# A change to a kernel

A Trainium2 kernel in Tile. Each change is traced through the code before it is run; then its result is given, and at the end why.

## The inputs

From the reference program:

~~~python
D_MODEL = 1024
BATCH = 1
SEQ = 2048
DEPTH = 1
MIX_WIDTH = D_MODEL
GLA_HEADS = 4
GLA_DK = 64
GLA_DV = 128
GLA_QK = GLA_HEADS * GLA_DK
GLA_V = GLA_HEADS * GLA_DV
GLA_GATE_RANK = 16
GLA_GATE_NORM = 16.0
HGRN_HEADS = 4
HGRN_DF = 128
HGRN_DV = 128
HGRN_F = HGRN_HEADS * HGRN_DF
HGRN_V = HGRN_HEADS * HGRN_DV
D_FF = 4 * D_MODEL
CHUNK = 64
EPS = 1e-6
IN_SPLITS = (GLA_QK, GLA_QK, GLA_V, GLA_V, GLA_GATE_RANK, HGRN_F, HGRN_F, HGRN_V, HGRN_V)
IN_COLS = sum(IN_SPLITS)
kernel_name = "hybrid_gla_hgrn2_sandwich_block"
_drawn_inputs = setup_inputs
def setup_inputs(seed: int = 0) -> dict:
    key = jax.random.key(seed)
    ks = jax.random.split(key, 16)
    f32 = jnp.float32
    def nrm(k, shape, fan_in):
        return jax.random.normal(k, shape, f32) * (fan_in ** -0.5)
    def gain(k, shape):
        return 1.0 + 0.02 * jax.random.normal(k, shape, f32)
    return {
        "x": jax.random.normal(ks[0], (BATCH, SEQ, D_MODEL), f32),
        "w_in": nrm(ks[1], (DEPTH, D_MODEL, IN_COLS), D_MODEL),
        "w_gk_up": nrm(ks[2], (DEPTH, GLA_GATE_RANK, GLA_QK), GLA_GATE_RANK),
        "b_gk": 0.02 * jax.random.normal(ks[3], (DEPTH, GLA_QK), f32),
        "gla_norm_w": gain(ks[4], (DEPTH, GLA_V)),
        "hgrn_norm_w": gain(ks[5], (DEPTH, HGRN_V)),
        "hgrn_lower_bounds": 0.01 * jax.random.normal(ks[6], (DEPTH + 1, HGRN_F), f32),
        "w_out": nrm(ks[7], (DEPTH, MIX_WIDTH, D_MODEL), MIX_WIDTH),
        "pre_mix_norm": gain(ks[8], (DEPTH, D_MODEL)),
        "post_mix_norm": gain(ks[9], (DEPTH, D_MODEL)),
        "pre_mlp_norm": gain(ks[10], (DEPTH, D_MODEL)),
        "post_mlp_norm": gain(ks[11], (DEPTH, D_MODEL)),
        "w_up": nrm(ks[12], (DEPTH, D_MODEL, D_FF), D_MODEL),
        "w_down": nrm(ks[13], (DEPTH, D_FF, D_MODEL), D_FF),
    }
def setup_inputs(seed=0):
    import zlib
    import numpy as np
    out = dict(_drawn_inputs(seed))
    spreads = {}
    factors = {'b_gk': 8.0,
     'gla_norm_w': 74.749,
     'hgrn_norm_w': 70.787,
     'hgrn_lower_bounds': 56.634,
     'post_mix_norm': 10.173,
     'pre_mlp_norm': 41.018,
     'post_mlp_norm': 58.079}
    for name, (base, spread) in spreads.items():
        noise = np.random.default_rng([zlib.crc32(name.encode()), seed]).standard_normal(out[name].shape)
        drawn = base * np.exp(spread * noise) if base else spread * noise
        out[name] = __import__('jax').numpy.asarray(drawn.astype(out[name].dtype))
    for name, factor in factors.items():
        out[name] = (out[name] * factor).astype(out[name].dtype)
    return out
~~~

## The kernel

This version passes the check below. Parts that the changes do not touch are left out, as marked.

~~~python
from contextlib import ExitStack
import numpy as np
import concourse.bass as bass
from concourse import mybir
F32 = mybir.dt.float32
F32R = mybir.dt.float32r
I32 = mybir.dt.int32
AF = mybir.ActivationFunctionType
ALU = mybir.AluOpType
AX = mybir.AxisListType
PSUM = bass.MemoryType.PSUM
DRAM = bass.MemoryType.DRAM
P = 128
T = 2048
D = 1024
KT = D // P
FF = 4096
TB = 512
NBLK = T // TB
NCH = TB // P
TM = 1024
GF = 2
NG = FF // P // GF
WM = 528
EPS = 1e-6
LIMIT = 64.0
# ... lines 27 to 65 stand in the diff
        if gain is None:
            nc.scalar.activation(hi, raw, AF.Copy)
            eng.tensor_sub(lo, raw, hi.bitcast(F32))
        else:
            nc.scalar.activation(hi, raw, AF.Copy, scale=gain)
            nc.vector.scalar_tensor_tensor(lo, raw, gain, hi.bitcast(F32), ALU.mult, ALU.subtract)
        return hi, lo
    def mm3(self, out, a, b, i, n):
        mm = self.nc.tensor.matmul
        mm(out, a[0], b[0], start=i == 0, stop=False)
        mm(out, a[0], b[1], start=False, stop=False)
        mm(out, a[1], b[0], start=False, stop=i == n - 1)
    def rstd(self, ss, width, n):
        nc = self.nc
        ms = self.t([P, n], "ms", bufs=4)
        nc.vector.tensor_scalar(ms, ss, 1.0 / width, EPS, ALU.mult, ALU.add)
        r = self.t([P, n], "rs", bufs=8)
        nc.gpsimd.tensor_tensor(r, ms, self.c["neghalf"][:, :n], ALU.pow)
        return r
    def sigmoid(self, out, z):
        nc = self.nc
# ... lines 87 to 120 stand in the diff
        nc.scalar.activation(e, e, AF.Exp)
        nc.vector.tensor_add(den, e[:, :, 0], e[:, :, 1])
        nc.vector.reciprocal(den, den)
        nc.vector.tensor_mul(self.lb, e[:, :, 0], den)
# ... lines 125 to 254 stand in the diff
        if self.exact:
            small = self.t([P, TB], "cti", I32, bufs=1)
            nc.vector.tensor_scalar(small, f, 2.0 ** -40, None, ALU.is_lt)
            gs = self.ct()
            nc.scalar.activation(gs, f, AF.Ln, scale=2.0 ** 64)
            nc.vector.tensor_scalar_add(gs, gs, -64.0 * float(np.log(2.0)))
            nc.vector.copy_predicated(g, small, gs)
        else:
# ... lines 263 to 268 stand in the diff
        for j in range(NCH):
            cols = slice(j * P, (j + 1) * P)
            nc.vector.tensor_tensor_scan(b[:, cols], c["ones"], g[:, cols], 0.0, ALU.mult, ALU.add)
        b3 = b.rearrange("p (c t) -> p c t", t=P)
        last = b3[:, :, P - 1]
        r = self.t([P, 2, NCH], "r", bufs=6)
        if not self.exact:
# ... lines 276 to 281 stand in the diff
            nc.vector.tensor_sub(f, b3[:, :, 0], mid)
            nc.vector.tensor_max(flag, flag, f)
# ... lines 284 to 297 stand in the diff
            mask = self.t([P, TB], "cti", I32, bufs=1)
            nc.sync.dma_start(mask, self.io["lmask"][l])
            if h:
                ql, kl = self.ct(), self.ct()
                nb = TB // (2 * h)
                bl, q3 = (z.rearrange("p (n w) -> p n w", w=2 * h) for z in (b, ql))
                nc.vector.tensor_sub(q3, bl, bl[:, :, h - 1:h].broadcast_to([P, nb, 2 * h]))
                nc.vector.tensor_scalar_max(kl, ql, 0.0)
                nc.vector.tensor_scalar_min(ql, ql, 0.0)
                nc.scalar.activation(ql, ql, AF.Exp, scale=scale)
                nc.scalar.activation(kl, kl, AF.Exp, scale=-scale)
# ... lines 309 to 312 left out
            for rows, pt in zip(heads, pts):
                self.scores(pt, ql, kl, rows, mask.rearrange("p (c t) -> p c t", t=P))
        nc.scalar.activation(r[:, 0, :], last, AF.Exp, scale=scale)
        e = self.ct()
        e3 = e.rearrange("p (c t) -> p c t", t=P)
        nc.vector.tensor_sub(e3, b3[:, :, P - 1:P].broadcast_to([P, NCH, P]), b3)
        nc.scalar.activation(e, e, AF.Exp, scale=scale)
# ... lines 320 to 326 stand in the diff
    def scores(self, pt, q, k, rows, mask):
        nc = self.nc
        sc = self.at()
        for j in range(NCH):
            a, m, e = j * P, j * P + 64, (j + 1) * P
            nc.tensor.matmul(sc[0:64, a:e], k[rows, a:m], q[rows, a:e], start=True, stop=True)
            nc.tensor.matmul(sc[64:P, m:e], k[rows, m:e], q[rows, m:e], start=True, stop=True)
# ... lines 334 to 347 stand in the diff
            if gla:
                for h in range(2):
                    rows = slice(64 * h, 64 * h + 64)
                    nc.tensor.matmul(U[rows, cols], kT[:, j * P + 64 * h:j * P + 64 * h + 64],
                                     v[:, j, h * P:(h + 1) * P], start=True, stop=True)
            else:
                nc.tensor.matmul(U[:, cols], kT[:, cols], v[:, j, i * P:(i + 1) * P], start=True, stop=True)
        S = self.S[si]
        St = self.ct()
        for j in range(NCH):
            cols = slice(j * P, (j + 1) * P)
            dst = St[:, (j + 1) * P:(j + 2) * P] if j < NCH - 1 else S
            if self.exact:
                if j == 0:
                    nc.vector.tensor_copy(St[:, cols], S)
                nc.vector.tensor_scalar_mul(dst, St[:, cols], r[:, 0, j:j + 1])
                nc.vector.tensor_add(dst, dst, U[:, cols])
            else:
                if j == 0:
                    nc.vector.tensor_scalar_mul(St[:, cols], S, r[:, 1, 0:1])
                nc.vector.tensor_add(dst, St[:, cols], U[:, cols])
                if j < NCH - 1:
                    nc.vector.tensor_scalar(dst, dst, r[:, 0, j:j + 1], r[:, 1, j + 1:j + 2], ALU.mult, ALU.mult)
# ... lines 371 to 517 stand in the diff
    nc.scalar.preload_act_table_set("natural_log_exp_and_others")
    with ExitStack() as ctx:
        ent = ctx.enter_context
        cp = ent(tc.tile_pool(name="consts", bufs=1))
        dp = ent(tc.tile_pool(name="scratch", bufs=1, space=DRAM))
        c = {}
        def load(key, shape, dt=F32):
            c[key] = cp.tile(shape, dt, name=f"c_{key}")
            nc.sync.dma_start(c[key], io[key])
        def const(key, shape, val):
            c[key] = cp.tile(shape, F32, name=f"c_{key}")
            nc.vector.memset(c[key], val)
        load("ident", [P, P])
        load("cmask", [P, P], I32)
        const("ones", [P, P], 1.0)
        const("neghalf", [P, NCH], -0.5)
        const("flag_a", [P, NCH], 0.0)
        const("flag_b", [P, NCH], 0.0)
        const("fmin", [P, 1], 1.0)
        h1d = dp.tile([T, D], F32, name="h1_scratch")
        h2d = dp.tile([D, T], F32, name="h2_scratch")
        fast = Layer(tc, io, c, False)
        fast.run(h1d, h2d)
        with tc.tile_pool(name="flagps", bufs=1, space=PSUM) as fps:
            w = cp.tile([P, 2 * NCH + 1], F32, name="fl_ok")
# ... lines 543 to 547 left out
            tot = fps.tile([1, 1], F32, name="fl_tot")
# ... lines 549 to 557 left out
def _layout(inp):
# ... lines 559 to 581 left out
    for h in LEVELS:
# ... lines 583 to 586 left out
        lm.append(np.tile(m.astype(np.int32), (1, NCH)))
    out["lmask"] = np.stack(lm)
    return out
def kernel(**inputs):
# ... lines 591 to 594 left out
    arrays, io = {}, {}
    for name, a in _layout(inputs).items():
        arrays[f"in_{name}"] = a
        io[name] = nc.dram_tensor(f"in_{name}", a.shape, mybir.dt.from_np(a.dtype), kind="ExternalInput").ap()
    io["out"] = nc.dram_tensor("out_0", (T, D), F32, kind="ExternalOutput").ap()
# ... lines 600 to 603 left out
~~~

## The check

Each version is built for the chip and then run in the instruction-level simulator with its race detector on. The run must end, and the outputs must be finite and agree with the reference within bounds. A version can fail by a data race, a semaphore race, a deadlock, NaN or inf, wrong values, a read of memory that it has not written, or a refusal by the build. The simulator fills memory that was never written with NaN and refuses most reads of bytes that still belong to an earlier tile. Tile gives a tile its slot at its first write; tiles of one tag take their slots in the order in which the code first writes them, while other ready work may be reordered; a deadlock over slots is found when the kernel is built.

## Change 1, to the kernel above

~~~diff
--- before.py
+++ after.py
@@ -27,39 +27,108 @@
 LEVELS = (64, 32, 16, 8, 4, 2, 1, 0)
 GLA_SCALE = 1.0 / 16.0
 GQ, GK, GV, GG, GLR, HQ, HF, HI, HG = 0, 256, 512, 1024, 1536, 1552, 2064, 2576, 3088
+class Weights:
+    LIVE = 12
+    RAW = 4
+    def __init__(self, layer):
+        self.layer, self.plan, self.raw, self.parts = layer, [], {}, {}
+        self.loaded = self.split = self.taken = self.freed = 0
+    def add(self, views, chan=False, eng="vector"):
+        self.plan.append((views, chan, eng))
+    def load(self):
+        y = self.layer
+        while self.loaded < len(self.plan) and self.loaded < self.split + self.RAW:
+            views, chan, _ = self.plan[self.loaded]
+            raw = y.t([P, WM], "wr")
+            at = 0
+            for v in views:
+                n = v.shape[-1] * (4 if chan else 1)
+                dst = raw[:, at:at + n]
+                if chan:
+                    dst = dst.rearrange("p (k n) -> p k n", n=P)
+                y.nc.sync.dma_start(dst, v)
+                at += n
+            self.raw[self.loaded] = raw[:, :at]
+            self.loaded += 1
+    def prep(self):
+        self.load()
+        y, i = self.layer, self.split
+        raw = self.raw.pop(i)
+        n = raw.shape[-1]
+        hi, lo = (y.t([P, WM], "w", F32R)[:, :n] for _ in range(2))
+        y.split(hi, lo, raw, eng=getattr(y.nc, self.plan[i][2]))
+        if self.plan[i][1]:
+            hi, lo = (z.rearrange("p (k n) -> p k n", n=P) for z in (hi, lo))
+        self.parts[i] = (hi, lo)
+        self.split += 1
+        self.load()
+    def pump(self, n):
+        while n and self.split < len(self.plan) and self.split - self.freed < self.LIVE:
+            self.prep()
+            n -= 1
+    def take(self):
+        if self.split == self.taken:
+            assert self.split - self.freed < self.LIVE
+            self.prep()
+        self.taken += 1
+        return self.parts.pop(self.taken - 1)
+    def free(self, n=1):
+        self.freed += n
 class Layer:
+    SLOTS = {"act": 32, "w": 24, "wr": 4, "wide": 8, "ct": 15}
+    LAG = 1
     def __init__(self, tc, io, consts, exact):
         self.tc, self.nc, self.io, self.c, self.exact = tc, tc.nc, io, consts, exact
         self.tag = "x" if exact else "f"
         self.n = 0
+        self.tasks = []
     def run(self, h1d, h2d):
         tc = self.tc
+        self.h1d, self.h2d = h1d, h2d
         with ExitStack() as ctx:
             self.sb = ctx.enter_context(tc.tile_pool(name=f"sb{self.tag}", bufs=1))
             self.ps = ctx.enter_context(tc.tile_pool(name=f"ps{self.tag}", bufs=1, space=PSUM))
-            self.mixer(h1d, h2d)
-            self.mlp(h1d, h2d)
+            self.plan()
+            self.mixer()
+            self.mlp()
     def name(self, s):
         self.n += 1
         return f"{s}_{self.tag}{self.n}"
-    SLOTS = {"act": 32, "ws": 4, "wsr": 2, "wm": 16, "wmr": 2, "wide": 8, "ct": 14}
     def t(self, shape, tag, dt=F32, bufs=None):
         n = self.SLOTS[tag] if bufs is None else bufs
-        if self.exact and tag in ("ct", "wmr"):
+        if self.exact and tag == "ct":
             n -= 1
         return self.sb.tile(shape, dt, tag=tag, name=self.name(tag), bufs=n)
-    def ct(self):
-        return self.t([P, TB], "ct")
+    def ct(self, dt=F32):
+        return self.t([P, TB], "ct", dt)
     def aslot(self):
         return self.t([P, TB], "act", F32R)
     def zp(self):
         return self.ps.tile([P, TB], F32, tag="zp", name=self.name("zp"), bufs=4)
     def at(self):
         return self.ps.tile([P, TB], F32, tag="at", name=self.name("at"), bufs=4)
+    def small(self, key, shape, dt=F32):
+        return self.sb.tile(list(shape), dt, name=self.name(key), bufs=1)
     def static(self, key, shape):
-        tl = self.sb.tile(shape, F32, name=self.name(key), bufs=1)
+        tl = self.small(key, shape)
         self.nc.sync.dma_start(tl, self.io[key])
         return tl
+    def spawn(self, task):
+        self.tasks.append(task)
+        return task
+    def step(self):
+        if not self.exact:
+            self.tasks = [t for t in self.tasks if next(t, self) is not self]
+    def drain(self, *tasks):
+        todo = list(tasks) or list(self.tasks)
+        if self.exact:
+            for t in todo:
+                for _ in t:
+                    pass
+        else:
+            while todo:
+                todo = [t for t in todo if next(t, self) is not self]
+        self.tasks = [t for t in self.tasks if t not in tasks] if tasks else []
     def split(self, hi, lo, raw, gain=None, eng=None):
         nc = self.nc
         eng = nc.vector if eng is None else eng
@@ -87,34 +156,78 @@
         nc.scalar.activation(out, z, AF.Exp, scale=-1.0)
         nc.scalar.activation(out, out, AF.Ln, bias=1.0)
         nc.scalar.activation(out, out, AF.Exp, scale=-1.0)
-    def mixer(self, h1d, h2d):
+    UNITS = (0, 2, 3, 1)
+    def value_cols(self, u):
+        vc, gc = (GV, GG) if u < 2 else (HI, HG)
+        cols = [(vc + u % 2 * 256, 256), (gc + u % 2 * 256, 256)]
+        if u == 0:
+            cols.insert(1, (GLR, 16))
+        return cols
+    def plan(self):
+        io = self.io
+        self.w = Weights(self)
+        def chan(src, cols):
+            for half in range(2):
+                for col in cols:
+                    rows = src[half * 512:half * 512 + 512, col:col + P]
+                    self.w.add([rows.rearrange("(k p) n -> p k n", p=P)], True, "gpsimd")
+        def down(g):
+            for f in range(g * GF, g * GF + GF):
+                for half in range(2):
+                    self.w.add([io["w_down"][f * P:(f + 1) * P, half * 512:half * 512 + 512]])
+        for b in range(NBLK):
+            for u in self.UNITS:
+                if u < 2:
+                    chan(io["w_in"], (GQ + u * P, GK + u * P))
+                else:
+                    for h in (2 * u - 4, 2 * u - 3):
+                        chan(io["w_in"], (HF + h * P,))
+                        chan(io["w_in"], (HQ + h * P,))
+                for k in range(KT):
+                    self.w.add([io["w_in"][k * P:(k + 1) * P, c0:c0 + n] for c0, n in self.value_cols(u)],
+                               eng="gpsimd")
+            for half in range(2):
+                for u in self.UNITS:
+                    for k in (2 * u, 2 * u + 1):
+                        self.w.add([io["w_out"][k * P:(k + 1) * P, half * 512:half * 512 + 512]])
+        for s in range(T // TM):
+            chan(io["w_up"], (0,))
+            chan(io["w_up"], (P,))
+            for g in range(NG):
+                if g + 1 < NG:
+                    chan(io["w_up"], ((2 * g + 2) * P,))
+                down(g)
+                if g + 1 < NG:
+                    chan(io["w_up"], ((2 * g + 3) * P,))
+    def mixer(self):
         r = self.stats(0)
         self.setup_mixer()
-        hn = self.prepare(0, r)
+        self.rs = {}
+        self.drain(r)
+        self.w.load()
+        self.hn = {0: []}
+        for _ in self.prepare(0):
+            pass
         for b in range(NBLK):
-            self.hn, self.oT = hn, {}
-            for u in (0, 2, 3, 1):
+            self.b, self.oT, self.g = b, {}, {}
+            for u in self.UNITS:
+                if u == 3 and b + 1 < NBLK:
+                    self.spawn(self.stats(b + 1))
                 self.unit(u)
-                if u == 3 and b + 1 < NBLK:
-                    r = self.stats(b + 1)
-            if b + 1 < NBLK:
-                hn = self.prepare(b + 1, r)
-            self.out_proj(b * TB, h1d, h2d)
+            self.out_proj(b)
     def setup_mixer(self):
         nc, sb = self.nc, self.sb
         self.pre_mix = self.static("pre_mix_norm", [P, KT])
         self.normw = self.static("norm_w", [P, 8])
         self.b_gk = self.static("b_gk", [P, 2])
-        wgk = self.t([P, TB], "ct")[:16, :256]
+        wgk = self.ct()[:16, :256]
         nc.sync.dma_start(wgk, self.io["w_gk_up"])
-        hi, lo = (sb.tile([16, 256], F32R, name=self.name("wgk"), bufs=1) for _ in range(2))
-        self.wgk = self.split(hi, lo, wgk)
+        self.wgk = self.split(self.small("wgk", (16, 256), F32R), self.small("wgk", (16, 256), F32R), wgk)
         lbr = self.static("hgrn_lower_bounds", [P, 4, 2])
         self.post = self.t([P, D], "post", bufs=1)
         nc.sync.dma_start(self.post, self.io["post_mix_norm"].broadcast_to([P, D]))
-        def small(key, shape=(P, 4)):
-            return sb.tile(list(shape), F32, name=self.name(key), bufs=1)
-        mx, e, den, self.lb, self.oml = small("lbm"), small("lbe", (P, 4, 2)), small("lbd"), small("lb"), small("oml")
+        mx, den, self.lb, self.oml = (self.small(x, (P, 4)) for x in ("lbm", "lbd", "lb", "oml"))
+        e = self.small("lbe", (P, 4, 2))
         nc.vector.tensor_max(mx, lbr[:, :, 0], lbr[:, :, 1])
         for r in range(2):
             nc.vector.tensor_sub(e[:, :, r], lbr[:, :, r], mx)
@@ -125,130 +238,150 @@
         nc.vector.tensor_scalar(self.oml, self.lb, -1.0, 1.0, ALU.mult, ALU.add)
         self.S, self.PT, self.npt = [], [], 0
         for i in range(6):
-            self.S.append(small("S", (P, P)))
+            self.S.append(self.small("S", (P, P)))
             nc.vector.memset(self.S[-1], 0.0)
-        for i in range(2):
-            self.PT.append(small("PT", (P, TB)))
+        for i in range(2 if self.exact else 3):
+            self.PT.append(self.small("PT", (P, TB)))
             nc.vector.memset(self.PT[-1], 0.0)
     def stats(self, b):
         nc = self.nc
+        xs = []
         out = []
         for t in range(NCH):
             x = self.t([P, D], "wide")
             nc.sync.dma_start(x, self.io["x"][b * TB + t * P:b * TB + (t + 1) * P, :])
+            if b:
+                yield
             ss = self.t([P, 1], "ss", bufs=6)
             nc.scalar.activation(x, x, AF.Square, accum_out=ss)
             out.append(self.rstd(ss, D, 1))
-        return out
-    def prepare(self, b, r):
+            if b:
+                yield
+        self.rs[b] = out
+    def prepare(self, b):
         nc, io, c = self.nc, self.io, self.c
-        rb = self.zp()
+        rb = self.at()
         for t in range(NCH):
             dg = self.t([P, P], "sq", bufs=2)
-            nc.vector.tensor_scalar_mul(dg, c["ident"], r[t])
+            nc.vector.tensor_scalar_mul(dg, c["ident"], self.rs[b][t])
             nc.tensor.matmul(rb[:, t * P:(t + 1) * P], c["ones"], dg, start=True, stop=True)
-        hn = []
+        rs = self.ct()
+        nc.scalar.activation(rs, rb, AF.Copy)
+        def load(k):
+            x = self.ct()
+            nc.sync.dma_start(x, io["xT"][k * P:(k + 1) * P, b * TB:(b + 1) * TB])
+            return x
+        nxt = load(0)
         for k in range(KT):
-            xt = self.t([P, TB], "act") if k < 6 else self.ct()
-            nc.sync.dma_start(xt, io["xT"][k * P:(k + 1) * P, b * TB:(b + 1) * TB])
-            nc.vector.scalar_tensor_tensor(xt, xt, self.pre_mix[:, k:k + 1], rb, ALU.mult, ALU.mult)
-            hn.append(self.split(self.aslot(), self.aslot(), xt))
-        return hn
-    def wstat(self, src, col):
-        raw = self.t([P, KT, P], "wsr")
-        self.nc.sync.dma_start(raw, src[:, col:col + P].rearrange("(k p) n -> p k n", p=P))
-        hi, lo = (self.t([P, KT, P], "ws", F32R) for _ in range(2))
-        return self.split(hi, lo, raw)
-    def zchan(self, col):
-        hi, lo = self.wstat(self.io["w_in"], col)
-        ps = self.zp()
-        for k in range(KT):
-            self.mm3(ps, (hi[:, k, :], lo[:, k, :]), self.hn[k], k, KT)
+            xt, nxt = nxt, load(k + 1) if k + 1 < KT else None
+            yield
+            nc.vector.scalar_tensor_tensor(xt, xt, self.pre_mix[:, k:k + 1], rs, ALU.mult, ALU.mult)
+            self.hn[b].append(self.split(self.aslot(), self.aslot(), xt))
+    def unit(self, u):
+        hn = self.hn[self.b]
+        self.vdone = dict(getattr(self, "vdone", {}))
+        self.vdone[u] = 0
+        if u < 2:
+            q, k = self.ct(), self.ct()
+            qz, kz = self.zchan(2)
+            self.nc.scalar.activation(q, qz, AF.Copy, scale=0.125)
+            self.nc.scalar.activation(k, kz, AF.Copy)
+            if u:
+                self.spawn(self.tile_task(u, 0, q, k, self.g[u], GLA_SCALE, self.b))
+        else:
+            for i in range(2):
+                h = 2 * u - 4 + i
+                fz, = self.zchan(1)
+                g, k = self.ct(), self.ct()
+                self.sigmoid(k, fz)
+                qz, = self.zchan(1)
+                q = self.ct()
+                self.sigmoid(q, qz)
+                self.nc.vector.tensor_mul(q, qz, q)
+                self.spawn(self.hgrn_task(u, i, h, q, k, g))
+        self.values(u)
+        if u == 0:
+            self.spawn(self.gla_task(q, k))
+        if self.exact:
+            self.drain()
+    def zchan(self, n):
+        ps = [self.zp() for _ in range(n)]
+        hn = self.hn[self.b]
+        for half in range(2):
+            self.w.pump(2)
+            w = [self.w.take() for _ in range(n)]
+            for k in range(4):
+                for z, (hi, lo) in zip(ps, w):
+                    self.mm3(z, (hi[:, k, :], lo[:, k, :]), hn[half * 4 + k], half * 4 + k, KT)
+                if n > 1 and k == 1:
+                    self.step()
+            self.w.free(n)
+            self.step()
         return ps
-    def wmov(self, src, k, pieces, eng=None):
-        width = sum(n for _, n in pieces)
-        raw = self.t([P, WM], "wmr")[:, :width]
-        at = 0
-        for col, n in pieces:
-            self.nc.sync.dma_start(raw[:, at:at + n], src[k * P:(k + 1) * P, col:col + n])
-            at += n
-        hi, lo = (self.t([P, WM], "wm", F32R)[:, :width] for _ in range(2))
-        return self.split(hi, lo, raw, eng=eng)
-    def unit(self, u):
-        gla, p = u < 2, u % 2
-        if u == 0:
-            v, sg = self.values(u)
-            tiles = [self.gla_tile(p)]
-        else:
-            tiles = [self.gla_tile(p)] if gla else [self.hgrn_tile(2 * p + i) for i in range(2)]
-            v, sg = self.values(u)
-        for i, tl in enumerate(tiles):
-            St = self.states(tl, v, gla, i, p if gla else 2 + 2 * p + i)
-            for h in range(2) if gla else (i,):
-                rows = slice(64 * h, 64 * h + 64) if gla else slice(0, P)
-                self.head(u, h, rows, tl, St, v, sg)
-    def gla_tile(self, p):
+    def values(self, u):
         nc, c = self.nc, self.c
-        y = self.zp()
-        self.mm3(y, tuple(w[:, p * P:(p + 1) * P] for w in self.wgk), self.glr, 0, 1)
-        bias = self.b_gk[:, p:p + 1]
-        e, g = self.ct(), self.ct()
-        nc.scalar.activation(e, y, AF.Abs, bias=bias)
-        nc.vector.tensor_scalar(g, y, bias, 0.0, ALU.add, ALU.min)
-        nc.scalar.activation(e, e, AF.Exp, scale=-1.0)
-        nc.scalar.activation(e, e, AF.Ln, bias=1.0)
-        nc.vector.tensor_sub(g, g, e)
-        q, k = self.ct(), self.ct()
-        nc.scalar.activation(q, self.zchan(GQ + p * P), AF.Copy, scale=0.125)
-        nc.scalar.activation(k, self.zchan(GK + p * P), AF.Copy)
-        return self.decays(q, k, g, GLA_SCALE)
-    def hgrn_tile(self, h):
-        nc = self.nc
-        fz = self.zchan(HF + h * P)
-        g, k = self.ct(), self.ct()
-        self.sigmoid(k, fz)
-        nc.vector.tensor_scalar(k, k, self.oml[:, h:h + 1], self.lb[:, h:h + 1], ALU.mult, ALU.add)
-        self.log_decay(g, k)
-        nc.vector.tensor_scalar(k, k, -1.0, 1.0, ALU.mult, ALU.add)
-        qz = self.zchan(HQ + h * P)
-        q = self.ct()
-        self.sigmoid(q, qz)
-        nc.vector.tensor_mul(q, qz, q)
-        return self.decays(q, k, g, 1.0)
-    def values(self, u):
-        nc, io, c = self.nc, self.io, self.c
-        gla, p = u < 2, u % 2
-        vc, gc = (GV, GG) if gla else (HI, HG)
-        pieces = [(vc + p * 256, 256), (gc + p * 256, 256)]
-        if u == 0:
-            pieces.insert(1, (GLR, 16))
-        w = [self.wmov(io["w_in"], k, pieces, nc.gpsimd) for k in range(KT)]
+        hn = self.hn[self.b]
         v = self.t([P, NCH, 256], "wide")
         sg = self.t([P, NCH, 256], "wide")
+        self.vg = dict(getattr(self, "vg", {}))
+        self.vg[u] = (v, sg)
+        w = []
         if u == 0:
-            gt = self.at()
+            self.glr = self.t([P, NCH, 16], "gl", bufs=1)
         for t in range(NCH):
             tok = slice(t * P, (t + 1) * P)
-            parts = ((0, 512),) if u else ((0, 272), (272, 528))
             zs = []
-            for lo, hi in parts:
+            for lo, hi in ((0, 512),) if u else ((0, 272), (272, 528)):
                 z = self.zp()[:, :hi - lo]
                 for k in range(KT):
-                    self.mm3(z, tuple(s[:, tok] for s in self.hn[k]), tuple(s[:, lo:hi] for s in w[k]), k, KT)
+                    if k % 4 == 0 and lo == 0:
+                        self.w.pump(2)
+                    if t == 0 and lo == 0:
+                        w.append(self.w.take())
+                    self.mm3(z, tuple(s[:, tok] for s in hn[k]), tuple(s[:, lo:hi] for s in w[k]), k, KT)
+                    if t == NCH - 1 and hi != 272:
+                        self.w.free()
+                    if k == (3 if u else 7):
+                        self.step()
                 zs.append(z)
             zv, zg = (zs[0][:, :256], zs[-1][:, -256:])
             nc.scalar.activation(v[:, t, :], zv, AF.Copy)
             if u == 0:
-                gl = self.t([P, 16], "gl", bufs=2)
-                nc.vector.tensor_copy(gl, zs[0][:, 256:272])
-                nc.tensor.transpose(gt[:16, tok], gl, c["ident"])
+                nc.vector.tensor_copy(self.glr[:, t, :], zs[0][:, 256:272])
             e = self.t([P, 256], "ge", bufs=1)
             self.sigmoid(e, zg)
             nc.vector.tensor_mul(sg[:, t, :], zg, e)
-        if u == 0:
-            hi, lo = (self.t([P, TB], "glr", F32R, bufs=2)[:16] for _ in range(2))
-            self.glr = self.split(hi, lo, gt[:16])
-        return v, sg
+            self.vdone[u] += 1
+            if u:
+                self.step()
+    def gla_task(self, q, k):
+        nc, c = self.nc, self.c
+        yield
+        gt = self.at()
+        for t in range(NCH):
+            nc.tensor.transpose(gt[:16, t * P:(t + 1) * P], self.glr[:, t, :], c["ident"])
+        glr = self.split(self.ct(F32R)[:16], self.ct(F32R)[:16], gt[:16])
+        yield
+        for p in range(2):
+            y = self.at()
+            self.mm3(y, tuple(w[:, p * P:(p + 1) * P] for w in self.wgk), glr, 0, 1)
+            bias = self.b_gk[:, p:p + 1]
+            e, g = self.ct(), self.ct()
+            nc.scalar.activation(e, y, AF.Abs, bias=bias)
+            nc.vector.tensor_scalar(g, y, bias, 0.0, ALU.add, ALU.min)
+            nc.scalar.activation(e, e, AF.Exp, scale=-1.0)
+            nc.scalar.activation(e, e, AF.Ln, bias=1.0)
+            nc.vector.tensor_sub(g, g, e)
+            self.g[p] = g
+            yield
+        yield from self.tile_task(0, 0, q, k, self.g[0], GLA_SCALE, self.b)
+    def hgrn_task(self, u, i, h, q, k, g):
+        nc = self.nc
+        nc.vector.tensor_scalar(k, k, self.oml[:, h:h + 1], self.lb[:, h:h + 1], ALU.mult, ALU.add)
+        self.log_decay(g, k)
+        nc.vector.tensor_scalar(k, k, -1.0, 1.0, ALU.mult, ALU.add)
+        yield
+        yield from self.tile_task(u, i, q, k, g, 1.0, self.b)
     def log_decay(self, g, f):
         nc = self.nc
         nc.scalar.activation(g, f, AF.Ln)
@@ -263,6 +396,43 @@
             m = self.t([P, 1], "fm", bufs=4)
             nc.vector.tensor_reduce(m, f, AX.X, ALU.min)
             nc.vector.tensor_tensor(self.c["fmin"], self.c["fmin"], m, ALU.min)
+    def tile_task(self, u, i, q, k, g, scale, blk):
+        gla = u < 2
+        heads = [(0, slice(0, 64)), (1, slice(64, P))] if gla else [(i, slice(0, P))]
+        r, pts = yield from self.decays(q, k, g, scale)
+        vdone, (v, sg) = self.vdone, self.vg.get(u, (None, None))
+        while self.vdone[u] < 3 and not self.exact:
+            yield
+        v, sg = self.vg[u]
+        kT = self.transposed(k)
+        if pts is None:
+            pts = [self.next_pt() for _ in heads]
+            mask = self.c["cmask"].unsqueeze(1).broadcast_to([P, NCH, P])
+            for pt, (h, rows) in zip(pts, heads):
+                self.scores(pt, q, k, rows, mask)
+        yield
+        while self.vdone[u] < 4:
+            yield
+        St = self.states(kT, r, v, gla, i, u if gla else 2 + 2 * (u - 2) + i)
+        yield
+        outs = []
+        for pt, (h, rows) in zip(pts, heads):
+            outs.append((h, *self.outputs(pt, q, St, v, h, rows)))
+        yield
+        for n, (h, o, rs) in enumerate(outs):
+            og = self.ct()
+            for j in range(NCH):
+                cols = slice(j * P, (j + 1) * P)
+                self.nc.vector.scalar_tensor_tensor(og[:, cols], o[:, cols], rs[:, j:j + 1],
+                                                    sg[:, j, h * P:(h + 1) * P], ALU.mult, ALU.mult)
+            outs[n] = (h, og)
+        yield
+        for h, og in outs:
+            tr = self.at()
+            for j in range(NCH):
+                self.nc.tensor.transpose(tr[:, j * P:(j + 1) * P], og[:, j * P:(j + 1) * P], self.c["ident"])
+            n = 2 * u + h
+            self.oT[n] = self.split(self.aslot(), self.aslot(), tr, self.normw[:, n:n + 1])
     def decays(self, q, k, g, scale):
         nc, c = self.nc, self.c
         b = self.ct()
@@ -276,6 +446,7 @@
             mid = b3[:, :, 63]
             d = g.rearrange("p (c t) -> p c t", t=P)
             nc.vector.tensor_sub(d, b3, b3[:, :, 63:64].broadcast_to([P, NCH, P]))
+            nc.vector.tensor_scalar(g, g, LIMIT / scale, -LIMIT / scale, ALU.min, ALU.max)
             f = self.t([P, NCH], "fl", bufs=4)
             nc.vector.tensor_sub(r[:, 0, :], last, mid)
             flag = c["flag_a"] if scale != 1.0 else c["flag_b"]
@@ -284,14 +455,15 @@
             nc.vector.tensor_scalar_mul(f, r[:, 0, :], -1.0)
             nc.vector.tensor_max(flag, flag, f)
             nc.vector.tensor_copy(r[:, 1, :], mid)
+            yield
+            nc.scalar.activation(b, g, AF.Exp, scale=-scale)
+            nc.scalar.activation(g, g, AF.Exp, scale=scale)
             nc.scalar.activation(r, r, AF.Exp, scale=scale)
-            nc.vector.tensor_scalar(g, g, LIMIT / scale, -LIMIT / scale, ALU.min, ALU.max)
-            e = self.ct()
-            nc.scalar.activation(e, g, AF.Exp, scale=-scale)
-            nc.vector.tensor_mul(k, k, e)
-            nc.scalar.activation(g, g, AF.Exp, scale=scale)
+            yield
+            nc.vector.tensor_mul(k, k, b)
             nc.vector.tensor_mul(q, q, g)
-            return dict(q=q, k=k, r=r)
+            yield
+            return r, None
         heads = (slice(0, 64), slice(64, P)) if scale != 1.0 else (slice(0, P),)
         pts = [self.next_pt() for _ in heads]
         for l, h in enumerate(LEVELS):
@@ -320,7 +492,8 @@
         nc.vector.tensor_mul(k, k, e)
         nc.scalar.activation(b, b, AF.Exp, scale=scale)
         nc.vector.tensor_mul(q, q, b)
-        return dict(q=q, k=k, r=r, pts=pts)
+        yield
+        return r, pts
     def next_pt(self):
         self.npt += 1
         return self.PT[self.npt % len(self.PT)]
@@ -334,14 +507,16 @@
         pt3, sc3 = (z.rearrange("p (c t) -> p c t", t=P) for z in (pt, sc))
         nc.vector.copy_predicated(pt3[0:64], mask[0:64], sc3[0:64])
         nc.vector.copy_predicated(pt3[64:P, :, 64:], mask[64:P, :, 64:], sc3[64:P, :, 64:])
-    def states(self, tl, v, gla, i, si):
-        nc, c = self.nc, self.c
-        k, r = tl["k"], tl["r"]
+    def transposed(self, k):
+        nc = self.nc
         tr = self.at()
         for j in range(NCH):
-            nc.tensor.transpose(tr[:, j * P:(j + 1) * P], k[:, j * P:(j + 1) * P], c["ident"])
+            nc.tensor.transpose(tr[:, j * P:(j + 1) * P], k[:, j * P:(j + 1) * P], self.c["ident"])
         kT = self.ct()
         nc.scalar.activation(kT, tr, AF.Copy)
+        return kT
+    def states(self, kT, r, v, gla, i, si):
+        nc = self.nc
         U = self.at()
         for j in range(NCH):
             cols = slice(j * P, (j + 1) * P)
@@ -371,147 +546,222 @@
                 else:
                     nc.vector.tensor_scalar_mul(dst, dst, r[:, 0, j:j + 1])
         return St
-    def head(self, u, h, rows, tl, St, v, sg):
-        nc, c = self.nc, self.c
-        q, k = tl["q"], tl["k"]
-        if self.exact:
-            pt = tl["pts"][h if len(tl["pts"]) > 1 else 0]
-        else:
-            pt = self.next_pt()
-            self.scores(pt, q, k, rows, c["cmask"].unsqueeze(1).broadcast_to([P, NCH, P]))
+    def outputs(self, pt, q, St, v, h, rows):
+        nc = self.nc
         o = self.at()
-        hc = slice(h * P, (h + 1) * P)
         ss = self.t([P, NCH], "ss4", bufs=4)
         for j in range(NCH):
             cols = slice(j * P, (j + 1) * P)
-            nc.tensor.matmul(o[:, cols], pt[:, cols], v[:, j, hc], start=True, stop=False)
+            nc.tensor.matmul(o[:, cols], pt[:, cols], v[:, j, h * P:(h + 1) * P], start=True, stop=False)
             nc.tensor.matmul(o[:, cols], q[rows, cols], St[rows, cols], start=False, stop=True)
         sq = self.t([P, P], "sq", bufs=2)
         for j in range(NCH):
             nc.scalar.activation(sq, o[:, j * P:(j + 1) * P], AF.Square, accum_out=ss[:, j:j + 1])
-        rs = self.rstd(ss, P, NCH)
-        og = self.ct()
-        for j in range(NCH):
-            cols = slice(j * P, (j + 1) * P)
-            nc.vector.scalar_tensor_tensor(og[:, cols], o[:, cols], rs[:, j:j + 1], sg[:, j, hc],
-                                           ALU.mult, ALU.mult)
-        tr = self.at()
-        for j in range(NCH):
-            nc.tensor.transpose(tr[:, j * P:(j + 1) * P], og[:, j * P:(j + 1) * P], c["ident"])
-        n = 2 * u + h
-        self.oT[n] = self.split(self.aslot(), self.aslot(), tr, self.normw[:, n:n + 1])
-    def out_proj(self, t0, h1d, h2d):
-        nc, io, c = self.nc, self.io, self.c
+        return o, self.rstd(ss, P, NCH)
+    def out_proj(self, b):
+        nc = self.nc
         mix = [self.t([P, D], "wide") for _ in range(NCH)]
         ss = [self.t([P, 2], "ssm", bufs=8) for _ in range(NCH)]
+        heads = [2 * u + h for u in self.UNITS for h in range(2)]
+        def part(z, t, w, ks):
+            for i in ks:
+                a = tuple(s[:, t * P:(t + 1) * P] for s in self.oT[heads[i]])
+                self.mm3(z, a, w[i], i, KT)
+        def evac(z, t, half):
+            nc.scalar.activation(mix[t][:, half * 512:half * 512 + 512], z, AF.Copy)
+            junk = self.ct()
+            nc.scalar.activation(junk, z, AF.Square, accum_out=ss[t][:, half:half + 1])
+        nxt = None
+        if b + 1 < NBLK:
+            self.hn[b + 1] = []
+            nxt = self.prepare(b + 1)
+        else:
+            nxt = self.mlp_input(0)
+        w, zs = [], []
+        for t in range(NCH):
+            self.w.pump(2)
+            zs.append(self.zp())
+            for i in range(6):
+                if t == 0:
+                    w.append(self.w.take())
+                part(zs[t], t, w, (i,))
+                if i % 3 == 2:
+                    self.step()
+        while len(self.oT) < 8:
+            self.step()
+        self.spawn(nxt)
+        w += [self.w.take(), self.w.take()]
+        for t in range(NCH):
+            part(zs[t], t, w, (6, 7))
+            if t == NCH - 1:
+                self.w.free(KT)
+            evac(zs[t], t, 0)
+            self.w.pump(2)
+            if t % 2:
+                self.step()
+        w = []
+        for t in range(NCH):
+            z = self.zp()
+            for i in range(KT):
+                if i % 4 == 0:
+                    self.w.pump(2)
+                if t == 0:
+                    w.append(self.w.take())
+                part(z, t, w, (i,))
+                if t == NCH - 1:
+                    self.w.free()
+                if i == 3:
+                    self.step()
+            evac(z, t, 1)
+            self.step()
+        self.tails = [self.spawn(self.residual(b * TB + t * P, mix[t], ss[t], t)) for t in range(NCH)]
+        if self.exact:
+            self.drain()
+        elif b + 1 < NBLK:
+            self.drain(nxt)
+        else:
+            while len(self.h2) < 1:
+                self.step()
+            self.mlp_task = nxt
+    def residual(self, t0, h1, ss, delay):
+        nc = self.nc
+        tok = slice(t0, t0 + P)
+        for _ in range(3 * delay):
+            yield
+        x = self.t([P, D], "wide")
+        nc.sync.dma_start(x, self.io["x"][tok, :])
+        tot = self.t([P, 1], "ss", bufs=6)
+        nc.vector.tensor_add(tot, ss[:, 0:1], ss[:, 1:2])
+        r = self.rstd(tot, D, 1)
+        yield
+        nc.vector.scalar_tensor_tensor(h1, h1, r, self.post, ALU.mult, ALU.mult)
+        nc.vector.tensor_add(h1, h1, x)
+        tot = self.t([P, 1], "ss", bufs=6)
+        nc.scalar.activation(x, h1, AF.Square, accum_out=tot)
+        r = self.rstd(tot, D, 1)
+        yield
+        nc.sync.dma_start(self.h1d[tok, :], h1)
+        nc.vector.tensor_scalar_mul(x, h1, r)
+        yield
+        for hh in range(2):
+            tr = self.at()
+            for j in range(4):
+                kk = hh * 4 + j
+                nc.tensor.transpose(tr[:, j * P:(j + 1) * P], x[:, kk * P:(kk + 1) * P], self.c["ident"])
+            st = self.ct()
+            nc.scalar.activation(st, tr, AF.Copy)
+            yield
+            nc.sync.dma_start(
+                self.h2d[hh * 512:hh * 512 + 512, tok].rearrange("(k p) t -> p k t", p=P),
+                st.rearrange("p (k t) -> p k t", t=P))
+    def mlp_input(self, s):
+        if s == 0:
+            self.pre_mlp = self.static("pre_mlp_norm", [P, KT])
+        self.h2 = []
+        def load(k, m):
+            t0 = s * TM + m * 512
+            raw = self.ct()
+            self.nc.sync.dma_start(raw, self.h2d[k * P:(k + 1) * P, t0:t0 + 512])
+            return raw
+        order = [(k, m) for m in range(TM // 512) for k in range(KT)]
+        nxt = load(*order[0])
+        row = []
+        for n, (k, m) in enumerate(order):
+            raw, nxt = nxt, load(*order[n + 1]) if n + 1 < len(order) else None
+            yield
+            row.append(self.split(self.aslot(), self.aslot(), raw, self.pre_mlp[:, k:k + 1]))
+            if k == KT - 1:
+                self.h2.append(row)
+                row = []
+    def mlp(self):
+        nc, io = self.nc, self.io
+        for s in range(T // TM):
+            w = [[self.w.take() for _ in range(2)] for _ in range(2)]
+            u2 = [[], []]
+            for m in range(TM // 512):
+                if len(self.h2) <= m:
+                    self.drain(self.mlp_task)
+                for f in range(2):
+                    self.up(u2[f], w[f], m)
+            self.w.free(4)
+            self.drain()
+            if s == 0:
+                self.post = self.t([P, D], "post", bufs=1)
+                nc.sync.dma_start(self.post, io["post_mlp_norm"].broadcast_to([P, D]))
+            acc = [self.t([P, D], "wide") for _ in range(TM // P)]
+            for g in range(NG):
+                nxt = []
+                w = []
+                for m in range(TM // 512):
+                    if g + 1 < NG:
+                        wu = []
+                        nxt.append([])
+                        for mm in range(TM // 512):
+                            self.up(nxt[-1], wu, mm)
+                        self.w.free(2)
+                    elif m == 0 and s + 1 < T // TM:
+                        self.mlp_task = self.spawn(self.mlp_input(s + 1))
+                    if m == 0:
+                        w = [[self.w.take() for _ in range(2)] for _ in range(GF)]
+                    for tt in range(4):
+                        t = 4 * m + tt
+                        self.w.pump(1)
+                        self.down(acc[t], u2, w, g, m, tt)
+                        if g == NG - 1:
+                            self.spawn(self.finish(s * TM + t * P, acc[t]))
+                        self.step()
+                self.w.free(4)
+                u2 = nxt
+        self.drain()
+    def up(self, row, w, m):
+        z = self.zp()
+        for k in range(KT):
+            if k % 4 == 0:
+                self.w.pump(1)
+                if len(w) < 2:
+                    w.append(self.w.take())
+            hi, lo = w[k // 4]
+            self.mm3(z, (hi[:, k % 4, :], lo[:, k % 4, :]), self.h2[m][k], k, KT)
+            if k == 3:
+                self.step()
+        r = self.ct()
+        self.nc.scalar.activation(r, z, AF.Relu)
+        self.nc.vector.tensor_mul(r, r, r)
+        parts = (self.ct(F32R), self.ct(F32R))
+        row.append(parts)
+        self.spawn(self.up_split(parts, r))
+        self.step()
+    def up_split(self, parts, r):
+        self.split(*parts, r)
+        yield
+    def down(self, acc, u2, w, g, m, tt):
         for half in range(2):
             hc = slice(half * 512, half * 512 + 512)
-            order = list(self.oT)
-            w = [self.wmov(io["w_out"], k, ((half * 512, 512),), nc.gpsimd) for k in order]
-            for t in range(NCH):
-                z = self.zp()
-                for i, k in enumerate(order):
-                    self.mm3(z, tuple(s[:, t * P:(t + 1) * P] for s in self.oT[k]), w[i], i, KT)
-                nc.scalar.activation(mix[t][:, hc], z, AF.Copy)
-                junk = self.ct()
-                nc.scalar.activation(junk, z, AF.Square, accum_out=ss[t][:, half:half + 1])
-        for t in range(NCH):
-            tok = slice(t0 + t * P, t0 + (t + 1) * P)
-            tot = self.t([P, 1], "ss", bufs=6)
-            nc.vector.tensor_add(tot, ss[t][:, 0:1], ss[t][:, 1:2])
-            r = self.rstd(tot, D, 1)
-            h1 = mix[t]
-            x = self.t([P, D], "wide")
-            nc.sync.dma_start(x, io["x"][tok, :])
-            nc.vector.scalar_tensor_tensor(h1, h1, r, self.post, ALU.mult, ALU.mult)
-            nc.vector.tensor_add(h1, h1, x)
-            nc.sync.dma_start(h1d[tok, :], h1)
-            tot = self.t([P, 1], "ss", bufs=6)
-            nc.scalar.activation(x, h1, AF.Square, accum_out=tot)
-            r = self.rstd(tot, D, 1)
-            nc.vector.tensor_scalar_mul(x, h1, r)
-            for hh in range(2):
-                tr = self.at()
-                for j in range(4):
-                    kk = hh * 4 + j
-                    nc.tensor.transpose(tr[:, j * P:(j + 1) * P], x[:, kk * P:(kk + 1) * P], c["ident"])
-                st = self.ct()
-                nc.scalar.activation(st, tr, AF.Copy)
-                nc.sync.dma_start(
-                    h2d[hh * 512:hh * 512 + 512, tok].rearrange("(k p) t -> p k t", p=P),
-                    st.rearrange("p (k t) -> p k t", t=P))
-    def mlp(self, h1d, h2d):
-        nc, io = self.nc, self.io
-        self.pre_mlp = self.static("pre_mlp_norm", [P, KT])
-        self.post = self.t([P, D], "post", bufs=1)
-        nc.sync.dma_start(self.post, io["post_mlp_norm"].broadcast_to([P, D]))
-        for s in range(T // TM):
-            h2 = self.load_h2(s, h2d)
-            acc = [self.t([P, D], "wide") for _ in range(TM // P)]
-            u2 = [self.up(h2, f) for f in range(GF)]
-            for g in range(NG):
-                nxt = []
-                w = [self.wdown(f) for f in range(g * GF, (g + 1) * GF)]
-                for m in range(TM // 512):
-                    if g + 1 < NG:
-                        nxt.append(self.up(h2, (g + 1) * GF + m))
-                    self.down(acc, u2, w, g, m)
-                u2 = nxt
-            for t in range(TM // P):
-                self.finish(s * TM + t * P, acc[t], h1d)
-    def load_h2(self, s, h2d):
-        out = [[None] * (TM // 512) for _ in range(KT)]
-        for m in range(TM // 512):
-            for k in range(KT):
-                t0 = s * TM + m * 512
-                raw = self.t([P, TB], "glr", bufs=2)
-                self.nc.sync.dma_start(raw, h2d[k * P:(k + 1) * P, t0:t0 + 512])
-                out[k][m] = self.split(self.aslot(), self.aslot(), raw, self.pre_mlp[:, k:k + 1])
-        return out
-    def up(self, h2, f):
-        nc = self.nc
-        hi, lo = self.wstat(self.io["w_up"], f * P)
-        row = []
-        for m in range(TM // 512):
-            z = self.zp()
-            for k in range(KT):
-                self.mm3(z, (hi[:, k, :], lo[:, k, :]), h2[k][m], k, KT)
-            r = self.ct()
-            nc.scalar.activation(r, z, AF.Relu)
-            uh, ul = (self.t([P, TB], "ct", F32R) for _ in range(2))
-            nc.vector.tensor_mul(r, r, r)
-            row.append(self.split(uh, ul, r))
-        return row
-    def wdown(self, f):
-        return [self.wmov(self.io["w_down"], f, ((half * 512, 512),)) for half in range(2)]
-    def down(self, acc, u2, w, g, m):
-        nc = self.nc
-        for tt in range(4):
-            t = 4 * m + tt
-            for half in range(2):
-                hc = slice(half * 512, half * 512 + 512)
-                z = self.at()
-                for i in range(GF):
-                    self.mm3(z, tuple(s[:, tt * P:(tt + 1) * P] for s in u2[i][m]), w[i][half], i, GF)
-                if g == 0:
-                    nc.scalar.activation(acc[t][:, hc], z, AF.Copy)
-                else:
-                    nc.vector.tensor_add(acc[t][:, hc], acc[t][:, hc], z)
-    def finish(self, t0, a, h1d):
-        nc = self.nc
+            z = self.at()
+            for i in range(GF):
+                self.mm3(z, tuple(s[:, tt * P:(tt + 1) * P] for s in u2[i][m]), w[i][half], i, GF)
+            if g == 0:
+                self.nc.scalar.activation(acc[:, hc], z, AF.Copy)
+            else:
+                self.nc.vector.tensor_add(acc[:, hc], acc[:, hc], z)
+    def finish(self, t0, a):
+        nc = self.nc
+        h1 = [self.ct() for _ in range(2)]
+        for half in range(2):
+            nc.sync.dma_start(h1[half], self.h1d[t0:t0 + P, half * 512:half * 512 + 512])
         ss = self.t([P, 2], "ssm", bufs=8)
         for half in range(2):
-            junk = self.t([P, 512], "glr", bufs=2)
+            junk = self.ct()
             nc.scalar.activation(junk, a[:, half * 512:half * 512 + 512], AF.Square, accum_out=ss[:, half:half + 1])
         tot = self.t([P, 1], "ss", bufs=6)
         nc.vector.tensor_add(tot, ss[:, 0:1], ss[:, 1:2])
         r = self.rstd(tot, D, 1)
+        yield
         for half in range(2):
             hc = slice(half * 512, half * 512 + 512)
-            h1 = self.t([P, 512], "glr", bufs=2)
-            nc.sync.dma_start(h1, h1d[t0:t0 + P, hc])
             nc.vector.scalar_tensor_tensor(a[:, hc], a[:, hc], r, self.post[:, hc], ALU.mult, ALU.mult)
-            nc.vector.tensor_add(a[:, hc], a[:, hc], h1)
+            nc.vector.tensor_add(a[:, hc], a[:, hc], h1[half])
+        yield
         nc.sync.dma_start(self.io["out"][t0:t0 + P, :], a)
 def build(tc, io, force=False):
     nc = tc.nc
~~~

### Trace

1. Hunks in order.
 - `Weights`: tag "w" has 24 slots of [P, WM], "wr" has 4. `LIVE = 12` pairs.
 - `SLOTS`: "ct" 15 (14 in the exact layer), "wide" 8, "act" 32.
 - `spawn`, `step`, `drain`: generators take the place of straight code.
 - `plan`, `mixer`, `stats`, `prepare`, `unit`, `zchan`, `values`: one weight stream; rb moves to "at" and is copied to ct.
 - `gla_task`, `hgrn_task`, `tile_task`: per-tile work. `PT` has 3 tiles when fast.
 - `decays`: exponentials reuse b and g; the clamp moves before the first yield.
 - `transposed`, `states`, `outputs`: `head` split up.
 - `out_proj`, `residual`, `mlp_input`, `mlp`, `up`, `up_split`, `down`, `finish`: the rest, with MLP raws, junk and h1 in "ct".

2. Does SBUF still fit? Per partition: act 65536, w 50688, wr 8448, wide 32768, ct 30720, post 4096, PT 6144, S 3072, which is 201472. Adding sq 1024, ge 1024, gl 256 and wgk 2048 gives 205824. About 54 small 32-byte slots add 1728, and the constants about 1800, so about 209350 bytes. The Trainium skill's SBUF page gives about 208 KiB usable, 212992 bytes. It fits by about 3.5 KiB. PSUM is four zp and four at tiles, eight banks.

3. Does the weight stream match its consumers? For u < 2, `chan` adds (Q, K) for half 0, then half 1; `zchan(2)` takes two per half. For HGRN it is F's two halves, then Q's, as `zchan(1)` twice. `values` takes eight with t == 0. `out_proj` takes 6, 2, then 8. In the MLP: four, then per g two, four, two. The plan has `(2g+2)`, `down(g)`, `(2g+3)`. The orders agree. Eight values pairs, or up 2 plus down 4 plus up 2, stay below 12, and `pump` stops at 12.

4. Is clamping g before the flag reads a change of value? The flag reads `b3`, `last` and `mid`, not g. `activation(b, g, AF.Exp, scale=-scale)` overwrites b after `mid` and `last` were copied into r. Closed.

5. Does the fast MLP fit in ct? Old u2 holds 2 f × 2 m × 2 = 8 tiles. At m=0 two `up` calls add 4, and r adds one: 13. `down` for m=0 ends the use of 4 old tiles; m=1 adds 4: 12 plus r. In `up`, `self.spawn(self.up_split(parts, r))` is followed by `self.step()`, which runs `self.split(*parts, r)` at once. So on the fast layer the parts are written before the next g reads them. Closed for fast.

6. Do the wide slots hold over the block edge? mix is 4, v and sg of units 3 and 1 are 4, and mix is first written in `evac` after `while len(self.oT) < 8`. `residual` delays tail t by 3t steps, so mix 0 ends before x of tail 1 begins. This count shows no excess.

7. The exact layer. `step` reads `if not self.exact:`, so it does nothing there. Tasks then run only in `drain`. In the mixer, `unit` ends with `if self.exact: self.drain()` and `out_proj` has the same, so hgrn, gla, tile, stats, prepare and residual tasks all run before their results are read. `self.g[1]` is set by unit 0's drain. Closed for the mixer.

8. The exact MLP, s=0. h2 has both rows from the drained `mlp_input(0)`. The first four `up` calls spawn four `up_split`; `self.drain()` runs them. g=0, m=0: two `up` calls allocate r and parts, append parts to `nxt`, spawn `up_split`; `step` does nothing. m=1: two more. `u2 = nxt`. g=1: `self.down(acc[t], u2, w, g, m, tt)` reads `u2[i][m]`. Has anything written those parts? The only writer is `self.split(*parts, r)` inside `up_split`, and no `drain` stands inside the g loop. The next one is s=1's `self.drain()`, after that pass's own first four `up` calls. So in code order the matmuls of g=1 come before the first write of their operands.

9. What does that mean for slots? A tile has its slot only at its first write. The matmul needs an address for parts that the later split would give, while that split, coming later in code, must wait for the earlier reader. Neither can start.

10. A second count, apart from that read: r is first written by the Relu in `up`, and its last reader is `up_split`, now delayed. g=0 leaves 4 r's live, g=1 8, g=2 12, g=3 would make 16. The exact ct tag has 14. The 15th r is the third `up` of g=3. Its slot can come only from an r whose `up_split` is after it in code, and that split first needs ct slots for its own parts, which come later in the same tag's order. The tag is stuck: a cycle over slots. The down matmuls cannot loosen it, since they free no r.

11. Is the exact layer built? The lines after `tot` are left out. The printed `Layer(tc, io, c, False)` for the fast one, the flags `flag_a`, `flag_b`, `fmin`, and the `self.exact` branches kept by this change point to a second `Layer` built under a condition. Its instructions are then scheduled whether the condition holds or not, so a run whose flags choose the fast result does not avoid a slot cycle found at build.

12. Further in the exact MLP: at s=1 `mlp_input(1)` has only been spawned. `self.h2` still has two rows, so `len(self.h2) <= m` is false and s=1's first `up` calls would use the first half's rows. This would be wrong values, met later and only if that layer ran.

13. Remaining: `finish` puts h1 and junk in ct, at most a few at once in the fast layer after `nxt` is empty at g=15. Gpsimd splits read raw SBUF and write SBUF, never PSUM; `split` with a PSUM source uses the vector engine by default. The PSUM rule of the Trainium skill, that GpSimd cannot touch PSUM, is kept.

14. Weighing: the fast path closes wherever it was counted. The exact MLP has `up_split` tasks that nothing runs before their results are read, and ct tiles that pile up past 14. Both are fixed by code order, on every schedule, and the first consequence is a deadlock over slots when the kernel is built. Less likely, the builder reports the unwritten operand as such first, or the left-out lines do not build that layer. The forecast is a deadlock.

Verdict before the run: it deadlocks (chance of passing: 10 in 100).

### Result

The version deadlocked.

~~~text
DeadlockException: Deadlock detected!
Tile ct_x3259_36637 (needed by I-36638, InstActivation from kernel.py::728) is waiting for a slot of tag 'ct' of pool 'sbx' (bufs=14); all of that tag's slots are held by ct_x3063_35601, ct_x3073_35643, ct_x3091_35749, ct_x3095_35779, ct_x3119_35897, ct_x3129_35939, ct_x3147_36045, ct_x3151_36075, ct_x3175_36193, ct_x3185_36235, ct_x3203_36341, ct_x3207_36371, ct_x3231_36489, ct_x3241_36531.
Tile zp_x3314_36908 (needed by I-36909, InstMatmult from kernel.py::144) is waiting for a slot of tag 'zp' of pool 'psx' (bufs=4); all of that tag's slots are held by zp_x3258_36612, zp_x3262_36642, zp_x3280_36748, zp_x3290_36790.
Tile w_x3403_37383 (needed by I-37385, InstActivation from kernel.py::136) is waiting for a slot of tag 'w' of pool 'sbx' (bufs=24); all of that tag's slots are held by w_x3266_36672, w_x3267_36673, w_x3271_36694, w_x3272_36695, w_x3281_36749, w_x3282_36750, w_x3284_36767, w_x3285_36768, w_x3322_36968, w_x3323_36969, w_x3327_36990, w_x3328_36991, w_x3337_37045, w_x3338_37046, w_x3340_37063, w_x3341_37064, w_x3378_37264, w_x3379_37265, w_x3383_37286, w_x3384_37287, w_x3393_37341, w_x3394_37342, w_x3396_37359, w_x3397_37360.
Tile wr_x3405_37387 (needed by I-37388, InstDMACopy from kernel.py::49) is waiting for a slot of tag 'wr' of pool 'sbx' (bufs=4); all of that tag's slots are held by wr_x3380_37268, wr_x3385_37290, wr_x3395_37345, wr_x3398_37363.
If the tiles on a line above must be live at the same time, raise bufs= for their tag or give some of them another tag.
  line 850, in kernel: with _tile.TileContext(nc) as tc:
~~~

## Trying a fix

Step 10 found this. The fourteen `ct` holders of `sbx` are its Relu results, through the second `up` of g=3; `ct_x3259_36637` is the third. The stalled `zp`, `w` and `wr` tiles follow. Draining after each `u2 = nxt` in the exact layer also mends steps 8 and 12.

~~~diff
--- before.py
+++ after.py
@@ -713,4 +713,6 @@
                 self.w.free(4)
                 u2 = nxt
+                if self.exact:
+                    self.drain()
         self.drain()
     def up(self, row, w, m):
~~~

Each g now holds 8 old parts and 4 Relu results, 12 of 14 `ct` slots; the old parts leave with this g's matmuls and make room for the 8 new ones. The drain after g=15 also runs `mlp_input(1)` and the `finish` tasks before the second half's first `up`. The fast layer's code is unchanged, and the message names no tile of it. A race or wrong values hidden by the failed build remain the main risk. Chance of passing: 80 in 100.

The patched version passed the check.

The pass confirms the repair for the build: the patch cures the slot cycle and keeps the weight stream and the fast layer's tasks. It was not run on a chip. It gives up no planned interleaving of tasks, as the exact layer had none. Running the split directly in `up` would mend the slots too, but not step 12. Whether the exact layer's values were exercised depends on left-out lines.

## Why change 1 failed

The rule stands under the heading The check: tiles of one tag are first written in code order. A slot whose last reader is a deferred task cannot return before that task, and the task's own parts are later tiles of the same tag. Before the change `up` called `self.split(uh, ul, r)` itself, so each r was released before the next `up`.

On a chip. The build stops while the instructions are being ordered, so no program exists and nothing reaches a chip.

The trace in hindsight. Step 10 decided it, and its count is the message's.

Step 9 is false: "Neither can start". By the plan and the name offsets, the 12 held w pairs are all `up` weights, four pairs of every eight. The `down` weights between them had been released, so those matmuls were ordered although their parts were unwritten. Step 14 names that read beside the pile-up of ct tiles; the pile-up alone made this deadlock.

Step 11 rested on left-out lines; pool `sbx` settles that the exact layer is built. The failed build ran neither the unwritten read of step 8 nor the stale `self.h2` of step 12. In the patched version the drain at the end of each g writes the parts before the next g reads them, and the one after g=15 runs `mlp_input(1)` before the second half's first `up`.

To carry over. When straight code becomes deferred tasks, check for each mode whether the call that runs them does anything there, and count the tiles whose last reader is a deferred task against that mode's `bufs`.
